# A change to a kernel

A Trainium2 kernel in Tile. Each change is traced through the code before it is run; then its result is given, and at the end why.

## The reference

~~~python
import jax, jax.numpy as jnp
from jax import lax
import numpy as np
D_MODEL = 1024
BATCH = 1
SEQ = 2048
DEPTH = 1
MIX_WIDTH = D_MODEL
CONV_WIDTH = MIX_WIDTH // 2
SGU_WIDTH = MIX_WIDTH - CONV_WIDTH
HEAD_DIM = 64
CONV_HEADS = CONV_WIDTH // HEAD_DIM
SGU_HEADS = SGU_WIDTH // HEAD_DIM
CONV_K = 3
CHUNK = 128
IN_COLS = 3 * CONV_WIDTH + 2 * SGU_WIDTH
D_FF = ((8 * D_MODEL // 3 + 255) // 256) * 256
N_MOD = 6
EPS = 1e-6
kernel_name = "hybrid_shortconv_chunked_sgu_adaln"
def rmsnorm(x, g):
    xf = x.astype(jnp.float32)
    xf = xf * lax.rsqrt(jnp.mean(xf * xf, axis=-1, keepdims=True) + EPS)
    return xf.astype(x.dtype) * g
def short_conv_mixer(bg, cg, h, conv_w):
    z = cg * h
    zp = jnp.pad(z, ((0, 0), (CONV_K - 1, 0), (0, 0)))
    s = z.shape[1]
    conv = sum(conv_w[k] * zp[:, k:k + s, :] for k in range(CONV_K))
    return bg * conv
def chunked_sgu_mixer(u, v, v_norm, w_s, b_s):
    bsz, s, _ = u.shape
    n_chunks = s // CHUNK
    v = rmsnorm(v, v_norm)
    vc = v.reshape(bsz, n_chunks, CHUNK, SGU_HEADS, HEAD_DIM)
    mask = jnp.tril(jnp.ones((CHUNK, CHUNK), dtype=w_s.dtype))
    ws = w_s * mask[None]
    mixed = jnp.einsum('hij,bcjhd->bcihd', ws, vc)
    mixed = mixed + jnp.transpose(b_s)[None, None, :, :, None]
    return u * mixed.reshape(bsz, s, SGU_WIDTH)
def setup_inputs(seed: int = 0) -> dict:
    key = jax.random.key(seed)
    ks = jax.random.split(key, 20)
    f32 = jnp.float32
    nrm = lambda k, shape, scale: jax.random.normal(k, shape, f32) * scale
    gain = lambda k, shape: 1.0 + 0.02 * jax.random.normal(k, shape, f32)
    return {
        "x": nrm(ks[0], (BATCH, SEQ, D_MODEL), 1.0),
        "c": nrm(ks[1], (BATCH, D_MODEL), 1.0),
        "w_mod": nrm(ks[2], (DEPTH, D_MODEL, N_MOD * D_MODEL), D_MODEL ** -0.5),
        "b_mod": nrm(ks[3], (DEPTH, N_MOD * D_MODEL), 0.01),
        "norm_mix": gain(ks[4], (DEPTH, D_MODEL)),
        "w_in": nrm(ks[5], (DEPTH, D_MODEL, IN_COLS), D_MODEL ** -0.5),
        "conv_w": nrm(ks[6], (DEPTH, CONV_K, CONV_WIDTH), CONV_K ** -0.5),
        "v_norm": gain(ks[7], (DEPTH, SGU_WIDTH)),
        "w_s": nrm(ks[8], (DEPTH, SGU_HEADS, CHUNK, CHUNK), CHUNK ** -0.5),
        "b_s": gain(ks[9], (DEPTH, SGU_HEADS, CHUNK)),
        "out_norm_a": gain(ks[10], (DEPTH, CONV_WIDTH)),
        "out_norm_b": gain(ks[11], (DEPTH, SGU_WIDTH)),
        "w_out": nrm(ks[12], (DEPTH, MIX_WIDTH, D_MODEL), MIX_WIDTH ** -0.5),
        "norm_ffn": gain(ks[13], (DEPTH, D_MODEL)),
        "w_up": nrm(ks[14], (DEPTH, D_MODEL, 2 * D_FF), D_MODEL ** -0.5),
        "w_down": nrm(ks[15], (DEPTH, D_FF, D_MODEL), D_FF ** -0.5),
        "norm_final": gain(ks[16], (D_MODEL,)),
    }
def reference(x, c, w_mod, b_mod, norm_mix, w_in, conv_w, v_norm, w_s, b_s,
              out_norm_a, out_norm_b, w_out, norm_ffn, w_up, w_down, norm_final):
    c_act = jax.nn.silu(c)
    for l in range(DEPTH):
        mod = c_act @ w_mod[l] + b_mod[l]
        sh_m, sc_m, g_m, sh_f, sc_f, g_f = [m[:, None, :] for m in jnp.split(mod, N_MOD, axis=-1)]
        h = rmsnorm(x, norm_mix[l]) * (1.0 + sc_m) + sh_m
        proj = h @ w_in[l]
        bg, cg, hc, u, v = jnp.split(
            proj, np.cumsum([CONV_WIDTH, CONV_WIDTH, CONV_WIDTH, SGU_WIDTH])[:4].tolist(), axis=-1)
        y_a = short_conv_mixer(bg, cg, hc, conv_w[l])
        y_b = chunked_sgu_mixer(jax.nn.gelu(u), jax.nn.gelu(v), v_norm[l], w_s[l], b_s[l])
        y_mix = jnp.concatenate([rmsnorm(y_a, out_norm_a[l]), rmsnorm(y_b, out_norm_b[l])], axis=-1)
        x = x + g_m * (y_mix @ w_out[l])
        h = rmsnorm(x, norm_ffn[l]) * (1.0 + sc_f) + sh_f
        gate, up = jnp.split(h @ w_up[l], 2, axis=-1)
        x = x + g_f * ((jax.nn.silu(gate) * up) @ w_down[l])
    return rmsnorm(x, norm_final)
_first_inputs = setup_inputs
def setup_inputs(seed=0):
    import zlib
    import numpy as np
    out = dict(_first_inputs(seed))
    spreads = {}
    factors = {'b_mod': 3.433,
     'norm_mix': 3.884,
     'v_norm': 8.0,
     'b_s': 8.0,
     'out_norm_a': 7.032,
     'out_norm_b': 7.067,
     'norm_ffn': 4.388,
     'norm_final': 2.906}
    for name, (base, spread) in spreads.items():
        noise = np.random.default_rng([zlib.crc32(name.encode()), seed]).standard_normal(out[name].shape)
        drawn = base * np.exp(spread * noise) if base else spread * noise
        out[name] = __import__('jax').numpy.asarray(drawn.astype(out[name].dtype))
    for name, factor in factors.items():
        out[name] = (out[name] * factor).astype(out[name].dtype)
    return out
_narrow_inputs = setup_inputs
def setup_inputs(seed=0):
    out = dict(_narrow_inputs(seed))
    wider = {'v_norm': 6.12, 'b_s': 4.27, 'out_norm_a': 3.33, 'out_norm_b': 3.36, 'norm_final': 3.24}
    for name, times in wider.items():
        mean = out[name].mean()
        out[name] = (mean + times * (out[name] - mean)).astype(out[name].dtype)
    return out
_drawn_inputs = setup_inputs
def setup_inputs(seed=0):
    import zlib
    import numpy as np
    out = dict(_drawn_inputs(seed))
    spreads = {}
    factors = {}
    for name, (base, spread) in spreads.items():
        noise = np.random.default_rng([zlib.crc32(name.encode()), seed]).standard_normal(out[name].shape)
        drawn = base * np.exp(spread * noise) if base else spread * noise
        out[name] = __import__('jax').numpy.asarray(drawn.astype(out[name].dtype))
    for name, factor in factors.items():
        out[name] = (out[name] * factor).astype(out[name].dtype)
    return out
~~~

## The kernel

This version passes the check below. Parts that the changes do not touch are left out, as marked.

~~~python
from contextlib import ExitStack, nullcontext
import concourse.bass as bass
import concourse.tile as tile
from concourse import mybir
from concourse.masks import make_identity
from concourse._compat import with_exitstack
F32 = mybir.dt.float32
F32R = mybir.dt.float32r
AF = mybir.ActivationFunctionType
ALU = mybir.AluOpType
P = 128
S = 2048
D = 1024
CW = 512
FF = 2816
HD = 64
NH = 8
Q = 512
NQ = S // Q
NB = 2
QB = NQ // NB
KT = D // P
CT = CW // P
NJ = FF // P
NPR = NJ // 2
EPS = 1e-6
HS = 0.375 ** 0.2
V_NMIX, V_NFFN, V_NFIN, V_ONA, V_ONB, V_CW, V_BMOD, V_BS = 0, 8, 16, 24, 28, 32, 44, 92
NVEC = 100
U_CONV, U_V, U_U, U_OUT, U_FF = 0, 12, 16, 20, 28
NU = U_FF + 3 * NJ
LEFT = {"P1": "A11", "P2": "A12", "P3": "S4", "P4": "A22", "P5": "S1", "P6": "S2", "P7": "S3"}
RIGHT = {"P1": "B11", "P2": "B21", "P3": "B22", "P4": "T4", "P5": "T1", "P6": "T2", "P7": "T3"}
RIGHTS = tuple(RIGHT.values())
# ... lines 35 to 47 left out
):
    nc = tc.nc
    const = ctx.enter_context(tc.tile_pool(name="const", bufs=1))
    pool = ctx.enter_context(tc.tile_pool(name="pool", bufs=1))
    psum = ctx.enter_context(tc.tile_pool(name="psum", bufs=8, space=bass.MemoryType.PSUM))
    gd = [{n: tc.dram_tile([P, NB, Q], F32, name=f"gd_{p}_{n}") for n in RIGHTS} for p in range(NPR)]
    sd = [tc.dram_tile([P, 4, 512], F32, name=f"sd_{p}") for p in range(NPR)]
    hd = [{n: tc.dram_tile([P, 4, Q], F32, name=f"hd_{b}_{n}") for n in RIGHTS} for b in range(NB)]
    xd = [[tc.dram_tile([P, 4, Q], F32, name=f"xd_{b}_{k}") for k in range(4)] for b in range(NB)]
    rd = [[tc.dram_tile([P, Q], F32, name=f"rd_{b}_{i}") for i in range(QB)] for b in range(NB)]
    def ps_tile(name):
        return psum.tile([P, Q], F32, tag="ps", name=name)
    def panel(name, shape, dt=F32R):
        return pool.tile(shape, dt, tag="panel", name=name, bufs=14)
    def xslot(name, shape, dt=F32):
        return pool.tile(shape, dt, tag="x", name=name, bufs=4)
    def wslot(name):
        return pool.tile([P, 2, 512], F32R, tag="w", name=name, bufs=6)
    def rawslot(name):
        return pool.tile([P, 1024], F32, tag="raw", name=name, bufs=4)
    def tmx(name):
        return pool.tile([P, Q + 2], F32, tag="t", name=name, bufs=17)
    def tmp(name):
        return tmx(name)[:, :Q]
    vec = const.tile([P, NVEC], F32, name="vec")
    ones_d = const.tile([P, P], F32, name="ones_d")
    nc.vector.memset(ones_d, 1.0 / D)
    ones_c = const.tile([P, P], F32, name="ones_c")
    nc.vector.memset(ones_c, 1.0 / CW)
    eps_t = const.tile([P, 1], F32, name="eps_t")
    nc.vector.memset(eps_t, EPS * HS ** -2)
    ident = const.tile([P, P], F32, name="ident")
    make_identity(nc, ident)
    mod = const.tile([P, 48], F32, name="mod")
    gain = const.tile([P, 2, KT], F32, name="gain")
    halo = const.tile([P, CT, 2], F32, name="halo")
    nc.vector.memset(halo, 0.0)
    vn_b = const.tile([P, CW], F32, name="vn_b")
    def vcol(i):
        return vec[:, i:i + 1]
    def gcol(dt):
        return mod[:, 40 + dt:41 + dt]
    def rsqrt_into(r, ms, n):
        nc.scalar.activation(r, ms, AF.Abs_reciprocal_sqrt, bias=eps_t, scale=HS ** -2)
        y = tmp("y")[:, :n]
        a = tmp("a")[:, :n]
        nc.vector.tensor_mul(y, r, r)
        nc.vector.scalar_tensor_tensor(out=y, in0=ms, scalar=EPS, in1=y, op0=ALU.add, op1=ALU.mult)
        nc.vector.scalar_tensor_tensor(
            out=a, in0=y, scalar=-10.0 / 3.0 * HS ** 2, in1=y, op0=ALU.add, op1=ALU.mult
        )
        nc.vector.scalar_tensor_tensor(out=r, in0=a, scalar=5.0 * HS ** 4, in1=r, op0=ALU.add, op1=ALU.mult)
    def square_into(acc, src, first, add=None):
        if first:
            square = nc.scalar.activation(acc, src, AF.Square)
        else:
            sq = tmp("sq")[:, :src.shape[-1]]
            square = nc.scalar.activation(sq, src, AF.Square)
            (add or nc.vector).tensor_add(acc, acc, sq)
        return square.ins
    def rms_finish(ms, n, name):
        r = tmp(f"R_{name}")[:, :n]
        rsqrt_into(r, ms, n)
        return r
    def rms_rows(sums, ones, name, ms=None):
        n = sums[0].shape[-1]
        ms = (ms or ps_tile(f"ms_{name}"))[:, :n]
        for k, s in enumerate(sums):
            nc.tensor.matmul(ms, ones, s, start=k == 0, stop=k == len(sums) - 1)
        return rms_finish(ms, n, name)
    def split(dst, src, sub=None):
        nc.scalar.copy(dst[:, 0, :], src)
        (sub or nc.vector).tensor_sub(dst[:, 1, :], src, dst[:, 0, :].bitcast(F32))
    last = {}
    def load_raw(u, name):
        raw = rawslot(f"raw_{name}")
        last["load"] = nc.sync.dma_start(raw, wts[u]).ins
        return raw
    def halves(u, name, slot=None):
        raw = load_raw(u, name)
        out = []
        for k in range(2):
            w = (slot or wslot)(f"w_{name}_{k}")
            split(w, raw[:, k * 512:k * 512 + 512])
            out.append(w)
        return out
    def mm3(ps, l_hi, l_lo, r_hi, r_lo, start, stop, onto=False):
        nc.tensor.matmul(ps, l_hi, r_hi, start=start, stop=False, skip_group_check=onto)
        nc.tensor.matmul(ps, l_hi, r_lo, start=False, stop=False, skip_group_check=onto)
        nc.tensor.matmul(ps, l_lo, r_hi, start=False, stop=stop, skip_group_check=onto)
    def project(ps, ws, hq, kts=range(KT)):
        for kt in kts:
            w = ws[kt // 4]
            ksl = slice(kt % 4 * P, kt % 4 * P + P)
            mm3(ps, w[:, 0, ksl], w[:, 1, ksl], hq[kt][:, 0, :], hq[kt][:, 1, :], kt == 0, kt == KT - 1)
    cw = xslot("cw", [P, 2, D])
    cb = cw[:, 0, :]
    def add_bias(t):
        nc.vector.tensor_add(mod[:, t:t + 1], mod[:, t:t + 1], vcol(V_BMOD + t))
    def modulation(t, w):
        nc.vector.scalar_tensor_tensor(
            out=w, in0=w, scalar=1.0, in1=cb, op0=ALU.mult, op1=ALU.mult, accum_out=mod[:, t:t + 1]
        )
        add_bias(t)
    def gains(i, g0, kt):
        nc.vector.scalar_tensor_tensor(
            out=gain[:, i, kt:kt + 1], in0=mod[:, 24 * i + 8 + kt:24 * i + 9 + kt], scalar=1.0,
            in1=vcol(g0 + kt), op0=ALU.add, op1=ALU.mult,
        )
    todo = list(range(16, 48))
    def more_modulation(n):
        for _ in range(min(n, len(todo))):
            t = todo.pop(0)
            raw = rawslot(f"wm_{t}")
            nc.sync.dma_start(raw, wmodT[t - 16])
            modulation(t, raw)
            if 32 <= t < 40:
                gains(1, V_NFFN, t - 32)
    def scaled(dst, src, r, i, kt):
        nc.vector.scalar_tensor_tensor(
            out=dst, in0=src, scalar=gain[:, i, kt:kt + 1], in1=r, op0=ALU.mult, op1=ALU.mult
        )
    def shifted(h, u, i, kt):
        sh = mod[:, 24 * i + kt:24 * i + kt + 1]
        nc.scalar.activation(h[:, 0, :], u, AF.Identity, bias=sh)
        nc.vector.scalar_tensor_tensor(
            out=h[:, 1, :], in0=u, scalar=sh, in1=h[:, 0, :].bitcast(F32), op0=ALU.add, op1=ALU.subtract
        )
    def load_x(q):
        xs = []
        for kt in range(KT):
            xt = tmx(f"xin_{q}_{kt}")[:, :Q]
            nc.sync.dma_start(xt, xT[q, :, kt, :])
            xs.append(xt)
        return xs
    def x_squares(q, xs, add=None):
        acc = tmp(f"acc_sx_{q}")
        for kt in range(KT):
            square_into(acc, xs[kt], kt == 0, add)
        return acc
    def hi_lo_views(name, n):
        out = []
        for k in range(n // 2):
            t = panel(f"{name}_{k}", [P, 2, 2, Q])
            out += [t[:, 0], t[:, 1]]
        return out
    class Inputs:
        def __init__(self, q):
            self.q, self.h, self.t = q, [], None
        def add(self, src, r, kt, busy=False):
# ... lines 198 to 210 left out
    class Conv:
        def __init__(self, b):
            self.b = b
            self.ya = None
            self.begun = set()
        def gate(self, ct, i, cg, hc, bg):
            b = self.b
            if self.ya is None:
# ... lines 219 to 237 left out
        def normalise(self, i):
            r = rms_rows([self.acc[i]], ones_c, f"a{self.b}_{i}")
            for ct in range(CT):
                nc.vector.tensor_mul(self.ya[i][:, ct, :], self.ya[i][:, ct, :], r)
        def split(self, i):
            views = hi_lo_views(f"ya_{self.b}_{i}", CT)
            for ct in range(CT):
                scaled_split(views[ct], self.ya[i][:, ct, :], vcol(V_ONA + ct))
            return views
    def scaled_split(h, src, col):
        nc.scalar.mul(h[:, 0, :], src, col)
        nc.vector.scalar_tensor_tensor(
            out=h[:, 1, :], in0=src, scalar=col, in1=h[:, 0, :].bitcast(F32), op0=ALU.mult, op1=ALU.subtract
        )
    def token_rms(t, name):
        n = Q // P
        ms = pool.tile([P, n], F32, tag="ms", name=f"ms_{name}", bufs=1)
        for c in range(n):
            sq = tmp(f"sq_{name}")
            nc.scalar.activation(sq, t[:, c, :], AF.Square, accum_out=ms[:, c:c + 1])
        nc.vector.tensor_scalar_mul(ms, ms, 1.0 / CW)
        r = pool.tile([P, n], F32, tag="rt", name=f"rt_{name}", bufs=2)
        rsqrt_into(r, ms, n)
        return r
    def token_major(u0, hqs, outs, name, after=lambda kt: None):
        pss = [[ps_tile(f"{name}_{i}_{c}") for c in range(Q // P)] for i in range(len(hqs))]
        for kt in range(KT):
# ... lines 265 to 293 left out
    def channel_major(y, name):
        out = hi_lo_views(f"yb_{name}", CT)
        for ct in range(CT):
            ps = ps_tile(f"tr_{name}_{ct}")
            for c in range(Q // P):
                csl = slice(c * P, c * P + P)
                nc.tensor.transpose(ps[:, csl], y[:, c, ct * P:ct * P + P], ident)
            scaled_split(out[ct], ps, vcol(V_ONB + ct))
        return out
    def spatial_weights(dst):
        nc.sync.dma_start(dst.rearrange("p (h i) -> p h i", h=NH), wsT)
        nc.gpsimd.affine_select(
            out=dst.rearrange("p (h i) -> p h i", h=NH), in_=dst.rearrange("p (h i) -> p h i", h=NH),
            compare_op=ALU.is_ge, fill=0.0, base=0, pattern=[[0, NH], [1, P]], channel_multiplier=-1,
        )
    def mixer(b, hT, conv, ws_sb, step):
        vn = [panel(f"v_{b}_{i}", [P, 4, Q], F32) for i in range(QB)]
        token_major(U_V, hT, vn, f"v{b}", lambda kt: (more_modulation(2), step()))
        for i in range(QB):
            conv.normalise(i)
        for i, v in enumerate(vn):
            r = token_rms(v, f"v{b}_{i}")
            for c in range(Q // P):
                nc.vector.scalar_tensor_tensor(
                    out=v[:, c, :], in0=v[:, c, :], scalar=r[:, c:c + 1], in1=vn_b, op0=ALU.mult, op1=ALU.mult
                )
        us = [panel(f"u_{b}_{i}", [P, 4, Q], F32) for i in range(QB)]
        y = []
        token_major(U_U, hT[:1], us[:1], f"u{b}_0", lambda kt: (more_modulation(1), step()))
        spatial_gate(us[0], vn[0], ws_sb, f"{b}_0")
        y.append(conv.split(0))
        def after(kt):
            step()
            if kt == 5:
                y[0] += channel_major(us[0], f"{b}_0")
        token_major(U_U, hT[1:], us[1:], f"u{b}_1", after)
        spatial_gate(us[1], vn[1], ws_sb, f"{b}_1")
        y.append(conv.split(1))
        return y, lambda: channel_major(us[1], f"{b}_1")
    def out_proj(b, y, late, step):
        xt = [xslot(f"x1_{b}_{k}", [P, 2, 2, Q]) for k in range(4)]
        for k in range(4):
            for d in range(2):
                nc.sync.dma_start(xt[k][:, d], xT[QB * b:QB * b + QB, :, 2 * k + d, :].rearrange("q p c -> p q c"))
        x1 = [xt[dt // 2][:, dt % 2] for dt in range(KT)]
        for i in range(QB):
            acc = tmp(f"s1_{b}_{i}")
            for dt in range(KT):
                ws = halves(U_OUT + dt, f"o{b}_{i}_{dt}")
                ps = ps_tile(f"o{b}_{i}_{dt}")
                project(ps, ws, y[i])
                x = x1[dt][:, i]
                nc.vector.scalar_tensor_tensor(
                    out=x, in0=ps, scalar=mod[:, 16 + dt:17 + dt], in1=x, op0=ALU.mult, op1=ALU.add
                )
                nc.sync.dma_start(xd[b][dt // 2][:, 2 * (dt % 2) + i, :], x)
                if dt < KT - 1:
                    square_into(acc, x, dt == 0)
                else:
                    sq = tmp("sq")
                    nc.scalar.activation(sq, x, AF.Square)
                if (i, dt) == (0, 1):
                    y[1] += late()
                step()
            late_rms.append((b, i, [acc, sq]))
    late_rms = []
    def finish_rms():
        for b, i, sums in late_rms:
            r = rms_rows(sums, ones_d, f"1{b}_{i}")
            nc.sync.dma_start(rd[b][i], r)
        late_rms.clear()
    def ffn_inputs(b):
        def put(name, kt, t):
            nc.sync.dma_start(hd[b][name][:, kt, :], t)
        def get(i, kt):
            t = tmp(f"b_{b}_{i}_{kt}")
            nc.sync.dma_start(t, xd[b][kt // 2][:, 2 * (kt % 2) + i, :])
            nc.gpsimd.tensor_mul(t, t, rs[i])
            nc.scalar.activation(
                t, t, AF.Identity, bias=mod[:, 24 + kt:25 + kt], scale=gain[:, 1, kt:kt + 1]
            )
            return t
        rs = [tmp(f"r_{b}_{i}") for i in range(QB)]
        for i in range(QB):
            nc.sync.dma_start(rs[i], rd[b][i])
        yield
        for kt in range(4):
            b11 = get(0, kt)
            put("B11", kt, b11)
            t1 = get(1, kt)
            yield
            nc.gpsimd.tensor_sub(t1, t1, b11)
            put("T1", kt, t1)
            t2 = get(1, kt + 4)
            put("B22", kt, t2)
            yield
            nc.gpsimd.tensor_sub(t2, t2, t1)
            put("T2", kt, t2)
            b21 = get(0, kt + 4)
            put("B21", kt, b21)
            yield
            nc.gpsimd.tensor_sub(b11, t2, b11)
            put("T3", kt, b11)
            nc.gpsimd.tensor_sub(b21, b21, t2)
            put("T4", kt, b21)
            yield
    def down_sums():
        def get(p, name):
            t = tmp(f"{name}_d{p}")
            u = U_FF + 3 * (2 * p + int(name[2]) - 1) + 2
            nc.sync.dma_start(t, wts[u][:, 512 * (int(name[1]) - 1):][:, :512])
            return t
        def put(p, name, t):
            nc.sync.dma_start(sd[p][:, ("S2", "S1", "S4", "S3").index(name), :], t)
        for p in range(NPR):
            a21, a22, a11 = [get(p, n) for n in ("A21", "A22", "A11")]
            yield
            nc.gpsimd.tensor_add(a21, a21, a22)
            put(p, "S1", a21)
            nc.gpsimd.tensor_sub(a11, a21, a11)
            put(p, "S2", a11)
            nc.gpsimd.tensor_sub(a22, a22, a11)
            put(p, "S3", a22)
            a12 = get(p, "A12")
            yield
            nc.gpsimd.tensor_sub(a12, a12, a11)
            put(p, "S4", a12)
            yield
    ORDER_UP = ("P1", "P2", "P5", "P6", "P7", "P4", "P3")
    ORDER_DOWN = ("P1", "P6", "P7", "P4", "P5", "P3", "P2")
    class Panel:
        def __init__(self, b):
            self.b, self.t = b, {}
        def load(self, name, k):
            t = panel(f"{name}_{self.b}_{k}", [P, 2, 2, Q])
            for i in range(2):
                raw = tmp(f"raw_{name}_{self.b}_{k}_{i}")
                nc.sync.dma_start(raw, hd[self.b][name][:, 2 * k + i, :])
                split(t[:, i], raw)
            self.t.setdefault(name, []).extend([t[:, 0], t[:, 1]])
        def steps(self):
            for p in ORDER_UP:
                for k in range(2):
                    self.load(RIGHT[p], k)
                    yield
        def product(self, p):
            for k in range(2):
                self.load(RIGHT[p], k)
    class Up:
        def __init__(self, b, j, t):
            self.b, self.j, self.t = b, j, t
            self.w, self.ps = {}, {}
            self.rg, self.ru = [load_raw(U_FF + 3 * j + k, f"gu{b}_{j}_{k}") for k in range(2)]
            self.sx = {}
        def put(self, name, src):
            if name[0] == "A":
                self.w[name] = wslot(f"{name}_{self.b}_{self.j}")
            else:
                k = "S1S2S3S4".index(name) // 4
                if k not in self.sx:
                    self.sx[k] = xslot(f"ws_{self.b}_{self.j}_{k}", [P, 2, 2, 512], F32R)
                self.w[name] = self.sx[k][:, int(name[1]) % 2]
            split(self.w[name], src)
        def weights(self, p):
            a11, a12, a21, a22 = self.rg[:, :512], self.rg[:, 512:], self.ru[:, :512], self.ru[:, 512:]
            if p == "P1":
                self.put("A11", a11)
                nc.gpsimd.tensor_add(a21, a21, a22)
                nc.gpsimd.tensor_sub(a11, a21, a11)
            elif p == "P2":
                self.put("A12", a12)
                nc.gpsimd.tensor_sub(a12, a12, a11)
            elif p == "P5":
                self.put("S1", a21)
            elif p == "P6":
                self.put("S2", a11)
            elif p == "P7":
                nc.gpsimd.tensor_sub(a21, a22, a11)
                self.put("S3", a21)
            elif p == "P4":
                self.put("A22", a22)
            else:
                self.put("S4", a12)
        def product(self, p):
            n = f"{self.b}_{self.j}"
            bank = {"P1": "a", "P2": "a", "P5": "d", "P3": "d", "P7": "c", "P4": "c", "P6": "b"}[p]
            first = p in ("P1", "P5", "P7", "P6")
            if first:
                self.ps[bank] = ps_tile(f"gu{n}_{bank}")
            ps = self.ps[bank]
            w, t = self.w[LEFT[p]], self.t[RIGHT[p]]
            for kt in range(4):
                ksl = slice(kt * P, kt * P + P)
                mm3(ps, w[:, 0, ksl], w[:, 1, ksl], t[kt][:, 0, :], t[kt][:, 1, :],
                    first and kt == 0, kt == 3, not first)
            getattr(self, "after_" + p, lambda: None)()
        def after_P1(self):
            self.u = tmx(f"u_{self.b}_{self.j}")[:, :Q]
            nc.scalar.copy(self.u, self.ps["a"])
        def after_P6(self):
            nc.vector.tensor_add(self.u, self.ps["b"], self.u)
        def after_P7(self):
            self.c22 = tmx(f"c22_{self.b}_{self.j}")[:, :Q]
            nc.vector.tensor_add(self.c22, self.ps["c"], self.u)
            nc.vector.tensor_add(self.c22, self.ps["d"], self.c22)
        def after_P2(self):
            self.s = tmp(f"s1_{self.b}_{self.j}")
            nc.scalar.activation(self.s, self.ps["a"], AF.Silu)
        def after_P4(self):
            self.g1 = tmp(f"g1_{self.b}_{self.j}")
            nc.vector.tensor_add(self.g1, self.ps["c"], self.u)
            nc.vector.tensor_mul(self.g1, self.g1, self.s)
        def after_P3(self):
            nc.vector.tensor_add(self.u, self.ps["d"], self.u)
            nc.scalar.activation(self.u, self.u, AF.Silu)
            nc.vector.tensor_mul(self.c22, self.c22, self.u)
    def up(b, t, step, after=lambda p: None):
        def sums(pair, us):
            def put(name, g):
                nc.sync.dma_start(gd[pair][name][:, b, :], g)
            (b11, t1), (b21, b22) = [(u.g1, u.c22) for u in us]
            nc.gpsimd.tensor_sub(t1, t1, b11)
            t2 = tmp(f"t2_{b}_{pair}")
            nc.gpsimd.tensor_sub(t2, b22, t1)
            put("B11", b11)
            put("B21", b21)
            put("B22", b22)
            put("T1", t1)
            put("T2", t2)
            nc.gpsimd.tensor_sub(b11, t2, b11)
            nc.gpsimd.tensor_sub(b21, b21, t2)
            put("T3", b11)
            put("T4", b21)
        for pair in range(NPR):
            us = [Up(b, 2 * pair + k, t) for k in range(2)]
            for p in ORDER_UP:
                for u in us:
                    u.weights(p)
            if pair:
                step()
            for p in ORDER_UP:
                for u in us:
                    u.product(p)
                if pair == NPR - 1:
                    after(p)
            if pair < NPR - 1:
                sums(pair, us)
        return lambda: sums(pair, us)
    def down(ready):
        x, ps = [[] for _ in range(NB)], {}
        fs = [Finish(b, x[b]) for b in range(NB)]
        def left(prod, p):
            w = wslot(f"{LEFT[prod]}_d{p}")
            name = LEFT[prod]
            if name[0] == "A":
                src = wts[U_FF + 3 * (2 * p + int(name[2]) - 1) + 2][:, 512 * (int(name[1]) - 1):][:, :512]
            else:
                src = sd[p][:, ("S2", "S1", "S4", "S3").index(name), :]
            raw = tmp(f"raw_{name}_d{p}")
            last["load"] = nc.sync.dma_start(raw, src).ins
            split(w, raw)
            return w
        def right(prod, p):
            t = panel(f"{RIGHT[prod]}_d{p}", [P, 2, NB * Q])
            raw = rawslot(f"raw_{RIGHT[prod]}_d{p}")
            nc.sync.dma_start(raw, gd[p][RIGHT[prod]].rearrange("p b q -> p (b q)"))
            split(t, raw)
            return [t[:, :, b * Q:b * Q + Q] for b in range(NB)]
        def products(prod, p, b, w, t, first):
            for s in range(4):
                ssl = slice(s * P, s * P + P)
                mm3(ps[b, s], w[:, 0, ssl], w[:, 1, ssl], t[:, 0, :], t[:, 1, :],
                    first and p == 0, p == NPR - 1, not first)
        def update(b, s, hi, i):
            dt = s + 4 * hi
            nc.vector.scalar_tensor_tensor(
                out=x[b][dt][:, i], in0=ps[b, s], scalar=gcol(dt), in1=x[b][dt][:, i], op0=ALU.mult, op1=ALU.add
            )
        lands = {"P1": (0, 0), "P6": (0, 1), "P7": (1, 1), "P4": (1, 0), "P5": (1, 1), "P3": (0, 1)}
        early = {("P1", p): (left("P1", p), right("P1", p)) for p in range(3)}
        ready()
        for prod in ORDER_DOWN[:-1]:
            first = prod in ("P1", "P5")
            if first:
                for b in range(NB):
                    for s in range(4):
                        ps[b, s] = ps_tile(f"d_{prod}_{b}_{s}")
            for p in range(NPR):
                w, t = early.pop((prod, p), None) or (left(prod, p), right(prod, p))
                for b in range(NB):
                    products(prod, p, b, w, t[b], first)
                if prod == "P1" and 2 <= p < 10:
                    b, k = (p - 2) % 2, (p - 2) // 2
                    xt = (panel if b else xslot)(f"x2_{b}_{k}", [P, 2, 2, Q], F32)
                    with tc.issue_after(last["load"]):
                        nc.sync.dma_start(xt.rearrange("p a q c -> p (a q) c"), xd[b][k])
                    x[b] += [xt[:, 0], xt[:, 1]]
                if p in (3, 7) and prod in ("P5", "P3"):
                    fs[p // 4].squares(int(prod == "P3"), range(4, KT))
            for b in range(NB):
                for s in range(4):
                    update(b, s, *lands[prod])
        lag = 3
        ready = {}
        for n in range(NPR + lag):
            while len(ready) < min(n + 4, NPR):
                ready[len(ready)] = left("P2", len(ready)), right("P2", len(ready))
            for b in range(NB):
                p = n - b * lag
                if p == 0:
                    for s in range(4):
                        ps[b, s] = ps_tile(f"d_P2_{b}_{s}")
                if 0 <= p < NPR:
                    w, t = ready[p]
                    products("P2", p, b, w, t[b], True)
            if n == 0:
                for f in fs:
                    f.squares(1, range(4))
                for f in fs:
                    f.normalise(1)
            for b in range(NB):
                if n == NPR - 1 + b * lag:
                    for s in range(4):
                        update(b, s, 0, 0)
                        fs[b].square(0, s)
            if n == NPR:
                fs[0].normalise(0)
        fs[1].normalise(0, (2, 5, 7))
    class Finish:
        def __init__(self, b, x):
            self.b, self.x, self.sums = b, x, {}
        def square(self, i, dt):
            sq = tmp("sq")
            nc.scalar.activation(sq, self.x[dt][:, i], AF.Square)
            self.sums.setdefault(i, []).append(sq)
        def squares(self, i, dts=range(KT)):
            acc = tmp(f"sf_{self.b}_{i}")
            for dt in dts:
                square_into(acc, self.x[dt][:, i], dt == dts[0], nc.gpsimd)
            self.sums.setdefault(i, []).append(acc)
        def normalise(self, i, shared=()):
            r = rms_rows(self.sums[i], ones_d, f"f{self.b}_{i}")
            for dt in range(KT):
                xi = self.x[dt][:, i]
                if dt in shared:
                    nc.scalar.mul(xi, xi, vcol(V_NFIN + dt))
                    nc.gpsimd.tensor_mul(xi, xi, r)
                else:
                    nc.vector.scalar_tensor_tensor(
                        out=xi, in0=xi, scalar=vcol(V_NFIN + dt), in1=r, op0=ALU.mult, op1=ALU.mult
                    )
                nc.sync.dma_start(outT[QB * self.b + i, :, dt, :], xi)
    def start():
        n = 8
        nc.scalar.activation(mod[:, 0:1], eps_t, AF.Silu)
        c_sb = rawslot("c_sb")[:1, :]
        nc.sync.dma_start(c_sb, crow)
        xs = load_x(0)
        nc.sync.dma_start(vec, vecs)
        cps = [ps_tile(f"c_{k}") for k in range(2)]
        for k in range(2):
# ... lines 655 to 657 left out
        pss = [ps_tile(f"c0_{u}_0") for u in range(n)]
        acc = tmp("sx_0")
        for kt in range(KT):
            square = square_into(acc, xs[kt], kt == 0)
            if kt in (3, 5):
                k = (kt - 3) // 2
                with tc.issue_after(square):
                    nc.scalar.activation(cb[:, k * Q:k * Q + Q], cps[k], AF.Silu, scale=float(D))
        nc.tensor.matmul(ms, ones_d, acc, start=True, stop=True)
        h0 = Inputs(0)
        for kt in range(KT):
# ... lines 669 to 686 left out
            if kt == 0:
                r = rms_finish(ms, Q, "x0")
                with tc.issue_after(nc.cur_bb.bb.instructions[-1]):
                    add_bias(0)
            h = h0.add(xs[kt], r, kt)
# ... lines 692 to 696 left out
        for k in range(2):
            half = panel(f"x_1_{k}", [P, 4, Q], F32)
            nc.sync.dma_start(half, xT[1, :, 4 * k:4 * k + 4, :])
            xs += [half[:, t, :] for t in range(4)]
        acc = x_squares(1, xs)
        row = {(u, 0): ps for u, ps in enumerate(pss)}
        def unit(u, i, h, ws=None):
            ws = ws or halves(U_CONV + u, f"c0_{u}_{i}")
            row[u, i] = ps_tile(f"c0_{u}_{i}")
            project(row[u, i], ws, h)
        def gate(ct, i):
            conv.gate(ct, i, *[row[3 * ct + k, i] for k in range(3)])
# ... lines 709 to 713 left out
        for kt in range(KT):
            h1.add(xs[kt], r, kt)
        gate(2, 0)
        spatial_weights(cw[:, 1, :])
        nc.sync.dma_start(vn_b, vnorm.partition_broadcast(P))
        for u in (9, 10, 11):
            unit(u, 0, h0.h)
# ... lines 721 to 727 left out
    def prepare(b, hT):
        for i in range(QB):
            q = QB * b + i
            with tc.issue_after(last["load"]):
                xs = load_x(q)
            yield
            h = Inputs(q)
            hT.append(h.h)
            acc = tmp(f"sx_{q}")
            for kt in range(KT):
                square_into(acc, xs[kt], kt == 0, nc.gpsimd)
                yield
            yield
            r = rms_rows([acc], ones_d, f"x{q}")
            for kt in range(KT):
                h.add(xs[kt], r, kt, True)
                yield
    def restart(b, hT, step):
        conv = Conv(b)
        ws_sb = xslot(f"ws_{b}", [P, D])
        spatial_weights(ws_sb)
        for ct in range(CT):
            ws = [halves(U_CONV + 3 * ct + k, f"c{b}_{ct}_{k}") for k in range(3)]
            for i in range(QB):
                row = []
                for k in range(3):
                    ps = ps_tile(f"c{b}_{3 * ct + k}_{i}")
                    project(ps, ws[k], hT[i])
                    row.append(ps)
                conv.gate(ct, i, *row)
                step()
            if ct == 0:
                finish_rms()
        return hT, conv, ws_sb
    def stepper(g, n=1):
        return lambda: [next(g, None) for _ in range(n)]
    hT, conv, ws_sb = start()
    y, late = mixer(0, hT, conv, ws_sb, lambda: None)
    hT = []
    g = prepare(1, hT)
    out_proj(0, y, late, stepper(g, 3))
    for _ in g:
        pass
    g = ffn_inputs(0)
    step = stepper(g)
    restart_step = lambda: None if late_rms else step()
    hT, conv, ws_sb = restart(1, hT, restart_step)
    y, late = mixer(1, hT, conv, ws_sb, step)
    for _ in g:
        pass
    panels = [Panel(b) for b in range(NB)]
    g = panels[0].steps()
    out_proj(1, y, late, stepper(g))
    for _ in g:
        pass
    g = ffn_inputs(1)
    def step():
        finish_rms()
        next(g, None)
        next(g, None)
    ready = up(0, panels[0].t, step, panels[1].product)
    ready()
    g = down_sums()
    next(g)
    next(g)
    down(up(1, panels[1].t, stepper(g, 4)))
def _columns(a):
    return a.reshape(-1, P).T
def _k_tiles(w):
    return w.reshape(-1, P, w.shape[1]).transpose(1, 0, 2)
def _layouts(x, c, w_mod, b_mod, norm_mix, w_in, conv_w, v_norm, w_s, b_s,
             out_norm_a, out_norm_b, w_out, norm_ffn, w_up, w_down, norm_final):
    import numpy as np
    units = []
    for ct in range(CT):
        for k in (1, 2, 0):
            o = k * CW + ct * P
            units.append(_k_tiles(w_in[0][:, o:o + P]))
    for o in (2048, 1536):
        for k in range(4):
            units.append(_k_tiles(w_in[0][2 * k * P:(2 * k + 2) * P, o:o + CW]))
    for dt in range(KT):
        units.append(_k_tiles(w_out[0][:, dt * P:dt * P + P]))
    for j in range(NJ):
        units.append(_k_tiles(w_up[0][:, j * P:j * P + P]))
        units.append(_k_tiles(w_up[0][:, FF + j * P:FF + j * P + P]))
        units.append(w_down[0][j * P:j * P + P])
    pairs = w_mod[0].T.reshape(6, KT, P, D)[:2].transpose(1, 2, 0, 3)
    vecs = np.concatenate(
# ... lines 817 to 828 left out
def kernel(**inputs):
    import numpy as np
    import concourse.bacc as bacc
    from concourse.bass_utils import run_bass_kernel_spmd
    nc = bacc.Bacc("TRN2", target_bir_lowering=False, num_devices=1, dynamic_dma_scratch_size=1024)
    arrays, args = {}, []
    for name, a in _layouts(**{k: np.asarray(v) for k, v in inputs.items()}).items():
        a = np.ascontiguousarray(a)
        arrays[f"in_{name}"] = a
        args.append(nc.dram_tensor(f"in_{name}", a.shape, mybir.dt.from_np(a.dtype), kind="ExternalInput").ap())
    out = nc.dram_tensor("outT", (NQ, P, KT, Q), F32, kind="ExternalOutput").ap()
    with tile.TileContext(nc) as tc:
        trunk_kernel(tc, *args, out)
    r = run_bass_kernel_spmd(nc, [arrays], core_ids=[0])
# ... lines 843 to 845 left out
~~~

## The check

Each version is built for the chip and then run in the instruction-level simulator with its race detector on. The run must end, and the outputs must be finite and agree with the reference within bounds. A version can fail by a data race, a semaphore race, a deadlock, NaN or inf, wrong values, a read of memory that it has not written, or a refusal by the build. The simulator fills memory that was never written with NaN and refuses most reads of bytes that still belong to an earlier tile. Tile gives a tile its slot at its first write; tiles of one tag take their slots in the order in which the code first writes them, while other ready work may be reordered; a deadlock over slots is found when the kernel is built.

## Change 1, to the kernel above

~~~diff
--- before.py
+++ after.py
@@ -362,9 +362,20 @@
             r = rms_rows(sums, ones_d, f"1{b}_{i}")
             nc.sync.dma_start(rd[b][i], r)
         late_rms.clear()
+    class Late:
+        def __init__(self):
+            self.stores = []
+        def put(self, dst, t):
+            self.stores.append((dst, t))
+        def flush(self):
+            with tc.issue_after(last["load"]):
+                for dst, t in self.stores:
+                    nc.sync.dma_start(dst, t)
+            self.stores = []
     def ffn_inputs(b):
+        late = Late()
         def put(name, kt, t):
-            nc.sync.dma_start(hd[b][name][:, kt, :], t)
+            late.put(hd[b][name][:, kt, :], t)
         def get(i, kt):
             t = tmp(f"b_{b}_{i}_{kt}")
             nc.sync.dma_start(t, xd[b][kt // 2][:, 2 * (kt % 2) + i, :])
@@ -382,63 +393,70 @@
             put("B11", kt, b11)
             t1 = get(1, kt)
             yield
+            late.flush()
             nc.gpsimd.tensor_sub(t1, t1, b11)
             put("T1", kt, t1)
             t2 = get(1, kt + 4)
             put("B22", kt, t2)
             yield
+            late.flush()
             nc.gpsimd.tensor_sub(t2, t2, t1)
             put("T2", kt, t2)
             b21 = get(0, kt + 4)
             put("B21", kt, b21)
             yield
+            late.flush()
             nc.gpsimd.tensor_sub(b11, t2, b11)
             put("T3", kt, b11)
             nc.gpsimd.tensor_sub(b21, b21, t2)
             put("T4", kt, b21)
             yield
+            late.flush()
     def down_sums():
+        late = Late()
         def get(p, name):
             t = tmp(f"{name}_d{p}")
             u = U_FF + 3 * (2 * p + int(name[2]) - 1) + 2
             nc.sync.dma_start(t, wts[u][:, 512 * (int(name[1]) - 1):][:, :512])
             return t
         def put(p, name, t):
-            nc.sync.dma_start(sd[p][:, ("S2", "S1", "S4", "S3").index(name), :], t)
+            late.put(sd[p][:, ("S2", "S1", "S4", "S3").index(name), :], t)
         for p in range(NPR):
             a21, a22, a11 = [get(p, n) for n in ("A21", "A22", "A11")]
-            yield
             nc.gpsimd.tensor_add(a21, a21, a22)
             put(p, "S1", a21)
             nc.gpsimd.tensor_sub(a11, a21, a11)
             put(p, "S2", a11)
+            yield
+            late.flush()
             nc.gpsimd.tensor_sub(a22, a22, a11)
             put(p, "S3", a22)
             a12 = get(p, "A12")
-            yield
             nc.gpsimd.tensor_sub(a12, a12, a11)
             put(p, "S4", a12)
             yield
-    ORDER_UP = ("P1", "P2", "P5", "P6", "P7", "P4", "P3")
+            late.flush()
+    ORDER_UP = ("P1", "P5", "P6", "P2", "P7", "P3", "P4")
     ORDER_DOWN = ("P1", "P6", "P7", "P4", "P5", "P3", "P2")
     class Panel:
         def __init__(self, b):
             self.b, self.t = b, {}
-        def load(self, name, k):
-            t = panel(f"{name}_{self.b}_{k}", [P, 2, 2, Q])
-            for i in range(2):
-                raw = tmp(f"raw_{name}_{self.b}_{k}_{i}")
-                nc.sync.dma_start(raw, hd[self.b][name][:, 2 * k + i, :])
-                split(t[:, i], raw)
-            self.t.setdefault(name, []).extend([t[:, 0], t[:, 1]])
+        def load(self, name):
+            self.raw = []
+            for kt in range(4):
+                raw = tmp(f"raw_{name}_{self.b}_{kt}")
+                nc.sync.dma_start(raw, hd[self.b][name][:, kt, :])
+                self.raw.append(raw)
+        def split(self, name):
+            self.t[name] = hi_lo_views(f"{name}_{self.b}", 4)
+            for kt in range(4):
+                split(self.t[name][kt], self.raw[kt])
         def steps(self):
             for p in ORDER_UP:
-                for k in range(2):
-                    self.load(RIGHT[p], k)
-                    yield
-        def product(self, p):
-            for k in range(2):
-                self.load(RIGHT[p], k)
+                self.load(RIGHT[p])
+                yield
+                self.split(RIGHT[p])
+                yield
     class Up:
         def __init__(self, b, j, t):
             self.b, self.j, self.t = b, j, t
@@ -460,24 +478,24 @@
                 self.put("A11", a11)
                 nc.gpsimd.tensor_add(a21, a21, a22)
                 nc.gpsimd.tensor_sub(a11, a21, a11)
+            elif p == "P5":
+                self.put("S1", a21)
+                nc.gpsimd.tensor_sub(a21, a22, a11)
+            elif p == "P6":
+                self.put("S2", a11)
             elif p == "P2":
                 self.put("A12", a12)
                 nc.gpsimd.tensor_sub(a12, a12, a11)
-            elif p == "P5":
-                self.put("S1", a21)
-            elif p == "P6":
-                self.put("S2", a11)
             elif p == "P7":
-                nc.gpsimd.tensor_sub(a21, a22, a11)
                 self.put("S3", a21)
-            elif p == "P4":
+            elif p == "P3":
+                self.put("S4", a12)
+            else:
                 self.put("A22", a22)
-            else:
-                self.put("S4", a12)
         def product(self, p):
             n = f"{self.b}_{self.j}"
-            bank = {"P1": "a", "P2": "a", "P5": "d", "P3": "d", "P7": "c", "P4": "c", "P6": "b"}[p]
-            first = p in ("P1", "P5", "P7", "P6")
+            bank = {"P5": "d", "P3": "d", "P2": "e"}.get(p, "a")
+            first = p in ("P1", "P5", "P2")
             if first:
                 self.ps[bank] = ps_tile(f"gu{n}_{bank}")
             ps = self.ps[bank]
@@ -486,60 +504,96 @@
                 ksl = slice(kt * P, kt * P + P)
                 mm3(ps, w[:, 0, ksl], w[:, 1, ksl], t[kt][:, 0, :], t[kt][:, 1, :],
                     first and kt == 0, kt == 3, not first)
-            getattr(self, "after_" + p, lambda: None)()
+            return getattr(self, "after_" + p)()
+        def copy(self, name, bank):
+            t = tmp(f"{name}_{self.b}_{self.j}")
+            return t, nc.scalar.copy(t, self.ps[bank]).ins
         def after_P1(self):
-            self.u = tmx(f"u_{self.b}_{self.j}")[:, :Q]
-            nc.scalar.copy(self.u, self.ps["a"])
+            self.s, ins = self.copy("s", "a")
+            return ins
+        def after_P5(self):
+            self.c22, ins = self.copy("c22", "d")
+            return ins
         def after_P6(self):
-            nc.vector.tensor_add(self.u, self.ps["b"], self.u)
+            self.u, ins = self.copy("u", "a")
+            return ins
+        def after_P2(self):
+            nc.vector.tensor_add(self.s, self.ps["e"], self.s)
+            return nc.scalar.activation(self.s, self.s, AF.Silu).ins
         def after_P7(self):
-            self.c22 = tmx(f"c22_{self.b}_{self.j}")[:, :Q]
-            nc.vector.tensor_add(self.c22, self.ps["c"], self.u)
-            nc.vector.tensor_add(self.c22, self.ps["d"], self.c22)
-        def after_P2(self):
-            self.s = tmp(f"s1_{self.b}_{self.j}")
-            nc.scalar.activation(self.s, self.ps["a"], AF.Silu)
-        def after_P4(self):
-            self.g1 = tmp(f"g1_{self.b}_{self.j}")
-            nc.vector.tensor_add(self.g1, self.ps["c"], self.u)
-            nc.vector.tensor_mul(self.g1, self.g1, self.s)
+            return nc.vector.tensor_add(self.c22, self.ps["a"], self.c22).ins
         def after_P3(self):
             nc.vector.tensor_add(self.u, self.ps["d"], self.u)
             nc.scalar.activation(self.u, self.u, AF.Silu)
-            nc.vector.tensor_mul(self.c22, self.c22, self.u)
-    def up(b, t, step, after=lambda p: None):
-        def sums(pair, us):
-            def put(name, g):
-                nc.sync.dma_start(gd[pair][name][:, b, :], g)
-            (b11, t1), (b21, b22) = [(u.g1, u.c22) for u in us]
+            return nc.vector.tensor_mul(self.c22, self.c22, self.u).ins
+        def after_P4(self):
+            return nc.vector.tensor_mul(self.s, self.ps["a"], self.s).ins
+    class Pair:
+        def __init__(self, b, p, t):
+            self.b, self.p = b, p
+            self.us = [Up(b, 2 * p + k, t) for k in range(2)]
+        def weights(self, prod):
+            for u in self.us:
+                u.weights(prod)
+        def product(self, prod):
+            for u in self.us:
+                ins = u.product(prod)
+            return ins
+        def put(self, name, g):
+            nc.sync.dma_start(gd[self.p][name][:, self.b, :], g)
+        def sums(self):
+            (b11, t1), (b21, b22) = [(u.s, u.c22) for u in self.us]
             nc.gpsimd.tensor_sub(t1, t1, b11)
-            t2 = tmp(f"t2_{b}_{pair}")
-            nc.gpsimd.tensor_sub(t2, b22, t1)
-            put("B11", b11)
-            put("B21", b21)
-            put("B22", b22)
-            put("T1", t1)
-            put("T2", t2)
-            nc.gpsimd.tensor_sub(b11, t2, b11)
-            nc.gpsimd.tensor_sub(b21, b21, t2)
-            put("T3", b11)
-            put("T4", b21)
-        for pair in range(NPR):
-            us = [Up(b, 2 * pair + k, t) for k in range(2)]
-            for p in ORDER_UP:
-                for u in us:
-                    u.weights(p)
-            if pair:
-                step()
-            for p in ORDER_UP:
-                for u in us:
-                    u.product(p)
-                if pair == NPR - 1:
-                    after(p)
-            if pair < NPR - 1:
-                sums(pair, us)
-        return lambda: sums(pair, us)
-    def down(ready):
+            self.t2 = tmp(f"t2_{self.b}_{self.p}")
+            nc.gpsimd.tensor_sub(self.t2, b22, t1)
+        def stores(self):
+            (b11, t1), (b21, b22) = [(u.s, u.c22) for u in self.us]
+            for name, g in (("B11", b11), ("B21", b21), ("B22", b22), ("T1", t1), ("T2", self.t2)):
+                self.put(name, g)
+            nc.gpsimd.tensor_sub(b11, self.t2, b11)
+            nc.gpsimd.tensor_sub(b21, b21, self.t2)
+        def last_stores(self):
+            self.put("T3", self.us[0].s)
+            self.put("T4", self.us[1].s)
+    def ups(panels, begin, backgrounds):
+        todo = [(b, p) for b in range(NB) for p in range(NPR)]
+        pair, before = begin, None
+        for n, (b, p) in enumerate(todo):
+            after = Pair(*todo[n + 1], panels[todo[n + 1][0]].t) if n + 1 < len(todo) else None
+            bg = backgrounds[b]
+            due = pair.due
+            for k, prod in enumerate(ORDER_UP):
+                ins = pair.product(prod)
+                with tc.issue_after(ins):
+                    if k == 0 and due:
+                        pair.weights(due)
+                    if k and after:
+                        after.weights(ORDER_UP[k - 1])
+                if p == NPR - 1 and b + 1 < NB:
+                    if k:
+                        panels[b + 1].split(RIGHT[ORDER_UP[k - 1]])
+                    panels[b + 1].load(RIGHT[prod])
+                elif p == 0 and b and k == 0:
+                    panels[b].split(RIGHT[ORDER_UP[-1]])
+                if before:
+                    if k == 0:
+                        before.sums()
+                    if k == 3:
+                        with tc.issue_after(last["load"]):
+                            before.stores()
+                    if k == 5:
+                        with tc.issue_after(last["load"]):
+                            before.last_stores()
+                if k in (2, 5):
+                    next(bg, None)
+            if after:
+                after.due = ORDER_UP[-1]
+            if p == NPR - 1:
+                for _ in bg:
+                    pass
+            before, pair = pair, after
+        return before
+    def down(last_pair):
         x, ps = [[] for _ in range(NB)], {}
         fs = [Finish(b, x[b]) for b in range(NB)]
         def left(prod, p):
@@ -571,7 +625,9 @@
             )
         lands = {"P1": (0, 0), "P6": (0, 1), "P7": (1, 1), "P4": (1, 0), "P5": (1, 1), "P3": (0, 1)}
         early = {("P1", p): (left("P1", p), right("P1", p)) for p in range(3)}
-        ready()
+        last_pair.sums()
+        last_pair.stores()
+        last_pair.last_stores()
         for prod in ORDER_DOWN[:-1]:
             first = prod in ("P1", "P5")
             if first:
@@ -776,21 +832,20 @@
     for _ in g:
         pass
     panels = [Panel(b) for b in range(NB)]
-    g = panels[0].steps()
+    def begin():
+        yield from panels[0].steps()
+    g = begin()
     out_proj(1, y, late, stepper(g))
     for _ in g:
         pass
-    g = ffn_inputs(1)
-    def step():
+    first = Pair(0, 0, panels[0].t)
+    for prod in ORDER_UP:
+        first.weights(prod)
+    first.due = None
+    def inputs():
         finish_rms()
-        next(g, None)
-        next(g, None)
-    ready = up(0, panels[0].t, step, panels[1].product)
-    ready()
-    g = down_sums()
-    next(g)
-    next(g)
-    down(up(1, panels[1].t, stepper(g, 4)))
+        yield from ffn_inputs(1)
+    down(ups(panels, first, [inputs(), down_sums()]))
 def _columns(a):
     return a.reshape(-1, P).T
 def _k_tiles(w):
~~~

### Trace

1. Hunks in order.
   - `Late` is added. `ffn_inputs` and `down_sums` queue stores to `hd`/`sd` and flush them one yield later, under `issue_after(last["load"])`.
   - `ORDER_UP` becomes P1, P5, P6, P2, P7, P3, P4.
   - `Panel.load` takes four "t" raws. `Panel.split` writes two "panel" tiles.
   - `Up.weights` is reordered, and the PSUM banks become a, d, e.
   - The `after_*` functions are rewritten around `s`, `c22`, `u`, and they return instructions.
   - `up` becomes `Pair` plus `ups`, with the next pair's loads and weights overlapped ("raw" 4, "w" 6, "x" 4, "t" 17).
   - `down` takes the last pair. The driver builds the first pair before `ups`.

2. Algebra of the banks. P1 starts `a`, and `s` = P1. P5 starts `d`, and `c22` = P5. P6 adds into `a`, so `u` = P1+P6. P2 starts `e`, so `s` = silu(P1+P2). P7 makes `a` = P1+P6+P7, and `c22` becomes that plus P5. P3 makes `d` = P5+P3, so `u` = silu(P1+P6+P5+P3) multiplies `c22`. P4 makes `a` = P1+P6+P7+P4, which multiplies `s`. With `T4 = b21 - t2` the sign of P4 is plus. These are the old `g1` and `c22`, so the values agree.

3. PSUM state. Is an accumulation after an intermediate read legal? `first and kt == 0` gives one start per bank per pair, and P6, P7, P4 and P3 come with start False and `skip_group_check` True. The Trainium skill's PSUM page allows a synchronised read of a partial sum in the middle of a group and says that clearing covers a whole bank; each tile has its own bank. The copy of `a` before P6 writes it is an ordinary read-then-write pair on one tile, which Tile orders. A pair needs six tiles; at n=0, k=2 four are live plus one `ms` tile for each late rms in turn, within 8. Each vector add or multiply has at most one PSUM input.

4. Weights in place. P1 stores A11, then `a21`=S1 and `a11`=S2. P5 stores S1 and then makes `a21`=`a22`-S2=S3. P6 stores S2. P2 stores A12 and then makes `a12`=S4. P7, P3 and P4 store S3, S4 and the untouched `a22`. Each `put` precedes the overwrite of its source.

5. Slots "w" and "x" under the overlap. At k=1, after P5, `after.weights("P1")` writes A11; the old A11 was last read at k=0. At k=2 the new S1/S2 tile follows product P6, the last reader of the old one. At k=4 A12 follows P2 (k=3). At k=5 the S3/S4 tile follows P3. A22 is written in the next trip at k=0 through `due`, after P4. Six and four slots suffice in code order.

6. Slots "raw". At n=1 `after = Pair(...)` loads pair 2 while pair 1's two `ru` tiles are still needed by `pair.weights(due)`. Two loads take the old `rg` slots; the other two must wait for code that stands later. Is this a cycle? What that later code needs is product P1 of pair 1, its copies into `s`, and free A22 slots. None of these needs the pair 2 load. The stores tied to `last["load"]` come only at k=2, 3 and 5. The waiting load therefore lets ready work pass, and it resolves if the "t" slots needed for `s` are there without those stores.

7. Slots "t". At k=0 the previous pair holds two `s` and two `c22` (4). Then come `s` (+2), `t2` (+1), `c22` (+2) and `u` (+2), giving 11 by k=2. `ffn_inputs` peaks at `rs` (2) plus three of `b11`, `t1`, `t2`, `b21`, so 5. The total is 16 of 17. At k=3 `stores` ends `t2` and both old `c22`; at k=5 P3 ends `u` and `last_stores` ends the old `s`. At n=0 there is no previous pair: the late `acc`/`sq` are 4, the new tiles 6, and R, y, a 3, so 13. `down_sums` needs 3. The count in step 6 therefore holds, and the load cycle stays open-ended.

8. Trip n=10. `inputs` needs 18 `next` calls: one to the first yield, sixteen more, and one to the end with the last flush. Two per trip finish it at n=8, so every `hd[1]` store stands before `panels[1].load`. At k=0 B11's four raws are loaded; at k=1 they are split into the two panels of old B11, whose last reader was P1 at k=0. The "t" peak is 11+4=15. T4 is loaded at k=6 and split at n=11, k=0, before P4 at k=6. `Pair(1,0)` holds the same dictionary, so it finds the names when it uses them.

9. Late stores. Could a tile change between `put` and `flush`? B11 is flushed in section 2, and `b11` changes in section 4. B22 is flushed just before `tensor_sub(t2, t2, t1)`. B21 is flushed before `b21` changes, and T1, T2, T3, T4 are not altered after `put`. In `down_sums`, `a21`, `a11`, `a22`, `a12` stay unchanged after their `put`. The final flush runs because the generators are drained by `for _ in g` and `for _ in bg`.

10. Panel steps in `out_proj`. Fourteen panels are wanted while `y[1]` holds four; the sixth split waits for the last projections. Meanwhile at most eight raws plus about four `acc`/`sq` tiles are live, below 17, so the projections finish. That closes with room to spare.

11. End of `ups`. The last trip has `after` None, but `due` still writes A22. `before` then names pair (1,10), and `down` stores its `gd` entries before the reads of p=10. The early reads take p=0..2, stored long before. `issue_after` edges always point to an earlier instruction. `Panel.split` calls the enclosing function `split`, since method names are not in scope there. No tile size grew.

12. Left out: the printed lines of `start` and `token_major` are partial, `spatial_gate` is not printed, and the diff does not touch them. The riskiest access is the pair n+1 load into the raw slots of `ru`. It is closed by `if k == 0 and due: pair.weights(due)`, which needs nothing from that load, with 16 of 17 "t" slots at the peak. A pass is expected, with a slot deadlock as the main remaining risk.

Verdict before the run: it passes the check (chance of passing: 82 in 100).

### Result

The version passed the check. It also gave the right result on a Trainium2 chip.

## Why change 1 passed

A near version produced NaN or inf:

~~~text
NonfiniteError: sd_10_153 has 65536 nan elements, 100%
~~~

From that version to this one:

~~~diff
--- before.py
+++ after.py
@@ -589,4 +589,7 @@
             if after:
                 after.due = ORDER_UP[-1]
+            if p == NPR - 1:
+                for _ in bg:
+                    pass
             before, pair = pair, after
         return before
~~~

The easiest place to break is the deferred store in `down_sums`. `late.put` only records a store, and `late.flush()` issues it one yield later. For each of 11 values of `p` the generator yields twice, so it has 22 yields, and the last flush stands behind the 22nd.

`if k in (2, 5): next(bg, None)` gives 2 calls in each of 11 trips, so 22 in all. Call 22 (pair (1,10), k=5) flushes S1 and S2 of `sd[10]`, records S3 and S4, and stops at the last yield. Only a 23rd resumption stores S3 and S4. `for _ in bg: pass` makes it, before `down` is entered.

The near version lacked those lines. `left` for P7 and P3 then read parts of `sd[10]` that nothing had written, and the fill is NaN. The message fits: `sd_10_153`, 65536 elements, which is 128 × 512, one slice. It does not name the slice; S3 for P7 is likely, being read first in code order.

The deciding rule comes from the code, by counting yields against `next` calls; the message confirms it. For `b == 0` the drain finds nothing left: `inputs` ends at call 18 of 22. The kernel before the change stored at once in `put`, so its last store stood before the last yield.

The trace in hindsight. The forecast was right. Step 9 decided it: "The final flush runs because the generators are drained by `for _ in g` and `for _ in bg`". It did not count `down_sums`: 22 `next` calls against the 23 needed. Step 8 counted only `inputs`, correctly at 18 calls.

Step 7 is false in "The count in step 6 therefore holds, and the load cycle stays open-ended": step 6 holds no total for "t", and no cycle exists, since `pair.weights(due)` needs nothing from the waiting load. Its total of 16 of 17 stands.

Step 6's "lets ready work pass" rested on scheduler freedom. The build settles the slot doubts of steps 6, 7 and 10. Step 12 named the raw load as the riskiest access; the final flush was the nearer risk.

To carry over. When stores are deferred past a generator's yield, count its yields against every `next` call, and find the line that resumes it after the last yield before the stored data is read.
